# A change to a kernel

A Trainium2 kernel in raw Bass. Each change is traced through the code before it is run; then its result is given, and at the end why.

## The inputs

From the reference program:

~~~python
D_MODEL = 1024
BATCH = 1
SEQ = 1024
DEPTH = 1
CHUNK = 64
N_MIXERS = 3
N_HEADS = 16
HEAD_DIM = D_MODEL // N_HEADS
Q_BLOCK = 128
SG_CHUNK = 128
SG_WIDTH = D_MODEL
SG_GROUPS = 8
SG_GROUP_DIM = SG_WIDTH // SG_GROUPS
CONV_WIDTH = 31
D_FF = 4 * D_MODEL
N_A = (DEPTH + 2) // N_MIXERS
N_B = (DEPTH + 1) // N_MIXERS
N_C = DEPTH // N_MIXERS
EPS = 1e-6
D_MIX = D_MODEL
D_POOL = D_MIX // 4
POOL_WINDOWS = (2, 4, 8, 16)
N_POOL_GROUPS = len(POOL_WINDOWS)
POOL_GROUP = D_POOL // N_POOL_GROUPS
D_RWKV = D_MIX - D_POOL
HEAD_SIZE = 64
N_RWKV_HEADS = D_RWKV // HEAD_SIZE
D_DECAY_LORA = 64
D_AAA_LORA = 64
D_GATE_LORA = 128
D_RWKV_IN = 3 * D_RWKV + D_DECAY_LORA + D_AAA_LORA + D_GATE_LORA
D_IN = D_POOL + D_RWKV_IN
N_GROUPS = 4
EXPERTS_PER_GROUP = 8
N_EXPERTS = N_GROUPS * EXPERTS_PER_GROUP
TOP_K = 2
D_EXPERT = D_MODEL // 4
ROW_BLOCK = 128
LN_EPS = 1e-5
LNX_EPS = 64e-5
DEEPNORM_ALPHA = (2.0 * DEPTH) ** 0.25
DEEPNORM_BETA = (8.0 * DEPTH) ** -0.25
def setup_inputs(seed=0):
    out = dict(first_inputs(seed))
    for name, value in second_inputs(seed + 1).items():
        if name != "x":
            out[name + "_2"] = value
    return out
def setup_inputs(seed=0):
    import zlib
    import numpy as np
    out = dict(_drawn_inputs(seed))
    spreads = {}
    factors = {'norm_mix': 4.219,
     'fox_q_norm': 5.695,
     'fox_k_norm': 6.257,
     'a0_2': 4.622,
     'k_k_2': 23.644,
     'k_a_2': 3.193,
     'lnx_b_2': 28.92,
     'ln1_b_2': 3.768,
     'router_group_b_2': 4.998,
     'router_expert_b_2': 7.635,
     'ln2_b_2': 5.52,
     'w_up_2': 4.148,
     'lnx_g_2': 3.401}
    for name, (base, spread) in spreads.items():
        noise = np.random.default_rng([zlib.crc32(name.encode()), seed]).standard_normal(out[name].shape)
        drawn = base * np.exp(spread * noise) if base else spread * noise
        out[name] = __import__('jax').numpy.asarray(drawn.astype(out[name].dtype))
    for name, factor in factors.items():
        out[name] = (out[name] * factor).astype(out[name].dtype)
    return out
~~~

## The kernel

This version passes the check below. Parts that the changes do not touch are left out, as marked.

~~~python
from contextlib import ExitStack
import concourse.bass as bass
from concourse import mybir
F32 = mybir.dt.float32
BF16 = mybir.dt.bfloat16
I32 = mybir.dt.int32
U32 = mybir.dt.uint32
ALU = mybir.AluOpType
ACT = mybir.ActivationFunctionType
AX = mybir.AxisListType
P = 128
S = 1024
# ... lines 13 to 34 left out
    def sem(self, name):
        handle = self.stack.enter_context(self.nc.semaphore(f"{self.tag}_{name}"))
        USED.append(handle)
        return handle
# ... lines 39 to 106 left out
def stage_norm_qkv(nc, x, cols1, w_ada, w_f, b_f, w_qkv, qk_gain, main, xres, modc, cols, silu, hT, wf, fb, ss, f_rows, gates, norm, gain, ident):
# ... lines 108 to 118 left out
    BLOCKS_OF = {"c11": (0, 0), "c22": (1, 1), "c21": (1, 0), "c12": (0, 1)}
    SQUARES = ("c11", "c22", "c21", "c12")
    with Scope(nc, "qkv") as s:
# ... lines 122 to 167 left out
        with nc.Block() as block:
# ... lines 169 to 188 left out
            def _(pe):
                def product(c, i, name):
# ... lines 191 to 197 left out
                    t1, t2 = i * P, NB + i * P
# ... lines 199 to 203 left out
                    weights = {"m1": lambda k: hT[:, k, t1:t1 + P], "m2": lambda k: hT[:, HK + k, t1:t1 + P],
                               "m5": lambda k: S1[k][:, i * P:(i + 1) * P], "m6": lambda k: S2[k][:, i * P:(i + 1) * P],
                               "m7": lambda k: hT[:, k, t2:t2 + P], "m4": lambda k: hT[:, HK + k, t2:t2 + P],
# ... lines 207 to 214 left out
                def turn(r):
# ... lines 216 to 246 left out
                for r in range(KT):
                    turn(r)
# ... lines 249 to 251 left out
                for r in range(KT, 2 * KT):
                    turn(r)
# ... lines 254 to 280 left out
            def _(act):
                def squares(c, i, name):
# ... lines 283 to 286 left out
                    t2, n2 = BLOCKS_OF[name]
                    at = c * QN + n2 * HN
                    nc.scalar.activation(sq, main[:, i + 4 * t2, at:at + HN], ACT.Square).then_inc(squared, 1)
# ... lines 290 to 349 left out
            def _(dve):
# ... lines 351 to 370 left out
                def block_of(c, i, name):
                    t2, n2 = BLOCKS_OF[name]
                    at = c * QN + n2 * HN
                    return main[:, i + 4 * t2, at:at + HN]
# ... lines 375 to 377 left out
                def reduce_squares(c, i, name):
                    t2, n2 = BLOCKS_OF[name]
                    dve.wait_ge(squared, square_at(c, i, name))
                    h = (c * QN + n2 * HN) // HD
                    nc.vector.tensor_reduce(ss[:, i + 4 * t2, h:h + HPB], sq.rearrange("p (h d) -> p h d", d=HD),
# ... lines 383 to 549 left out
def stage_attention(nc, x, xres, qkv, norm, gain, tail, f_rows, w_ada, w_o, silu, ada_acc, ident, ident16, future16):
    first = attention_turns()
    with Scope(nc, "att") as s:
# ... lines 553 to 562 left out
        turn = s.ps("turn", [P, 2, NB])
# ... lines 564 to 578 left out
        with nc.Block() as block:
# ... lines 580 to 603 left out
            def _(pe):
                def turn_qk(p, r):
# ... lines 606 to 610 left out
                    for j in range(4):
                        last = nc.tensor.transpose(turn[:, 0, j * P:(j + 1) * P], qkv[:, 4 * (r % 2) + j, cols(r // 2, p)], ident[:])
# ... lines 613 to 634 left out
                def turn_p(g, c):
                    i = tile_of(g)
                    for h in range(2):
# ... lines 638 to 641 left out
                        for j in range(4 * c, min(4 * c + 4, i + 1)):
                            last = nc.tensor.transpose(turn[:, h, (j % 4) * P:(j % 4 + 1) * P],
# ... lines 644 to 659 left out
                def turn_r(p, half):
                    pe.wait_ge(spread, 2 * p + half + 1)
                    pe.wait_ge(left[0], first["r", p, half])
                    for n in range(4):
                        last = nc.tensor.transpose(turn[:, 0, n * P:(n + 1) * P], rwide[:, half, n, :], ident[:])
# ... lines 665 to 687 left out
            def _(dve):
# ... lines 689 to 705 left out
                def take_p(g, c):
# ... lines 707 to 710 left out
                    nc.vector.tensor_copy(probT[g % 2][:, 1, c * NB:c * NB + w], turn[:, 1, 0:w]).then_inc(left[1], 1)
# ... lines 712 to 755 left out
            def _(act):
                def take_qk(p, r):
                    act.wait_ge(turned[0], first["qk", p, r] + 1)
                    dst = qkv[:, 4 * (r % 2):4 * (r % 2) + 4, cols(r // 2, p)]
                    src = turn[:, 0, :].rearrange("p (a b) -> p a b", b=P)
# ... lines 761 to 764 left out
                def take_p(g, c):
# ... lines 766 to 769 left out
                    nc.scalar.copy(probT[g % 2][:, 0, c * NB:c * NB + w], turn[:, 0, 0:w]).then_inc(left[0], 1)
                def take_r(p, half):
# ... lines 772 to 774 left out
                    nc.scalar.copy(rT, turn[:, 0, :]).then_inc(left[0], 1)
# ... lines 776 to 825 left out
def finish_pass(nc, dve, C, gate, xres, t1, ended, base, copied):
# ... lines 827 to 852 left out
    yield from row(m5, t1 + 1, 1, at22)
# ... lines 854 to 856 left out
    yield from row(m1, t1, 0, at11)
# ... lines 858 to 860 left out
    yield from row(m4, t1 + 1, 0, at21)
# ... lines 862 to 865 left out
    yield from row(m3, t1, 1, at12)
def stage_out_mlp(nc, main, tail, early, w1, w2, w_head, xres, ada_acc, b_ada, cols, modc, gates, ones, ident):
# ... lines 868 to 872 left out
    with Scope(nc, "mlp") as s:
# ... lines 874 to 950 left out
        def last_user(place):
            users = []
            for n in range(2 * FPAIRS):
                users += [(n, name) for name in PRODUCTS]
                if 1 <= n <= 4:
                    users += [("turn", 2 * (n - 1)), ("turn", 2 * (n - 1) + 1)]
# ... lines 957 to 974 left out
        with nc.Block() as block:
# ... lines 976 to 1018 left out
            def _(pe):
# ... lines 1020 to 1024 left out
                def out_product(q, name):
# ... lines 1026 to 1028 left out
                    t1, t2 = 2 * q, 2 * q + 1
# ... lines 1030 to 1033 left out
                    rows, cols_of = {"m1": (main[:, t1, 0:NB], WO11), "m2": (main[:, t1, NB:D], WO21), "m5": (OS1, OT1),
                                     "m6": (OS2, OT2), "m7": (main[:, t2, 0:NB], WO12), "m4": (main[:, t2, NB:D], OT4),
# ... lines 1036 to 1040 left out
                def turn_h(half, c):
# ... lines 1042 to 1047 left out
                    else:
                        b = turn_bank(c)
                        read_before(("turn", c))
# ... lines 1051 to 1053 left out
                def read_before(place):
# ... lines 1055 to 1057 left out
                    if user[0] == "turn":
# ... lines 1059 to 1102 left out
                def down_product(g, j, name):
                    t1, t2 = ((2 * (g % 2) + e) * P for e in range(2))
# ... lines 1105 to 1109 left out
                    lhsT, rhs = {"m1": (raw(0, t1), weight(0, 0)), "m2": (raw(1, t1), weight(1, 0)),
                                 "m3": (S[:, 3 * P:4 * P], weight(1, 1)), "m4": (raw(1, t2), T[2]),
# ... lines 1112 to 1116 left out
                    for need in NEEDS.get(name, ()):
# ... lines 1118 to 1240 left out
            def _(dve):
# ... lines 1242 to 1296 left out
                def down_sums(g, j, i, x):
# ... lines 1298 to 1317 left out
                    else:
                        t1, t2 = ((2 * (g % 2) + e) * P for e in range(2))
                        A11, A12, A21, A22 = (hidden(2 * j + f)[:, t:t + P] for f, t in ((0, t1), (1, t1), (0, t2), (1, t2)))
# ... lines 1321 to 1350 left out
                def out_take(q, name):
# ... lines 1352 to 1357 left out
                    needs = {"u3": "u2", "u4": "u2", "c22": "u3", "c21": "u3", "c12": "u4"}.get(name)
# ... lines 1359 to 1456 left out
LEVELS = 6
# ... lines 1458 to 1461 left out
class Steps:
    def __init__(self, sem, names):
        self.sem, self.names = sem, names.split()
    def at(self, i, name):
        return i * len(self.names) + self.names.index(name) + 1
# ... lines 1467 to 1475 left out
def stage_pool(nc, main, tail, early, head_cols, pool_w, inv_count, lora_in, gate, xres, y_dram, ident, pre, A):
# ... lines 1477 to 1479 left out
    with Scope(nc, "pool") as s:
# ... lines 1481 to 1498 left out
        with nc.Block() as block:
# ... lines 1500 to 1521 left out
            def _(pe):
                def project(half, n):
                    b = place(half, n)
                    if half and b >= 4:
                        pe.wait_ge(x_taken, KT)
                    at = NB * (1 - half)
                    for k in range(KT):
                        last = nc.tensor.matmul(ps[:, b, :], lhsT=ws[:, n, k, :], rhs=xT[:, k, at:at + NB],
                                                start=(k == 0), stop=(k == KT - 1))
                    last.then_inc(mm, 1)
# ... lines 1532 to 1538 left out
                for n in GROUP_ORDER:
                    project(0, n)
# ... lines 1541 to 1547 left out
                for n in GROUP_ORDER:
                    project(1, n)
# ... lines 1550 to 1613 left out
                    nc.vector.scalar_tensor_tensor(out=dif[:, n, lo:(half + 1) * NB], in0=dst[:, PAD + lo:hi],
                                                   scalar=hc[:, 4 + n:5 + n], in1=z[:, n, PAD + lo:hi],
                                                   op0=ALU.mult, op1=ALU.subtract).then_inc(mapped, 1)
                for _ in finish_pass(nc, dve, copies, gate, xres, 6, ended, 0, lambda i: None):
                    pass
                nc.vector.memset(z[:, :, 0:PAD], 0.0).then_inc(cleared, 1)
                nc.vector.memset(acc[:, :, 0:PAD], 0.0).then_inc(cleared, 1)
                dve.wait_ge(ended, 15)
                dve.wait_ge(cleared, 2)
                dve.wait_ge(c_in, 48)
                for half in range(2):
                    for n in LORA:
                        lora_mix(half, n)
                    dve.wait_ge(lora, 2 * half + 2)
                    for n in POOLED:
                        pool_sums(half, n)
                        dve.wait_ge(mapped, 2 * half + POOLED.index(n) + 1)
def stage_rwkv(nc, ps, main, tail, early, pre, w_rkv, lora_up, ln_rows, lora_in, w_mix, ident):
    UT = 2 * P
    UNITS = PAIRS * WPAIRS
    NW = UT // WIN
    HALVES = P // WIN
    MID = WIN // 2 - 1
    TOP = LEVELS - 1
    with Scope(nc, "rwkv") as s:
        ws, up, par_all, gains, cst, head_of, keep = pre.ws, pre.up, pre.par_all, pre.gains, pre.cst, pre.head_of, pre.keep
        xT, mixT = main[:, :, 2 * D:3 * D], main[:, :, 0:D]
        halves = tail[:, 768:768 + UNITS * NPAR]
        rest_ka = tail[:, 1024:1024 + UNITS * NPAR]
        rk_all = tail[:, 1280:1280 + 2 * UNITS].rearrange("p (u h) -> p u h", h=2)
        causal = cst[:, 0:4, :].rearrange("p a b -> p (a b)")
        level = [cst[:, 4 + n, :] for n in range(LEVELS)]
        same_place = cst[:, 4 + LEVELS, :]
        Z = s.sb("Z", [P, 3, UT + 1])
        rkv = s.sb("rkv", [P, 3, UT])
        R, K, V = (rkv[:, n, :] for n in range(3))
        T0, LW, L, LM, SA, AG, RK, KK, SQ, EP, EN, EX = (
            early[:, n * UT:(n + 1) * UT] for n in range(12))
        ends = s.sb("ends", [P, NW + 1])
        fac_log = s.sb("fac_log", [P, NW])
        fac_exp = s.sb("fac_exp", [P, NW])
        fac_in = s.sb("fac_in", [P, NW - 1])
        n2 = s.sb("n2", [P, 2, 2])
        bon = s.sb("bon", [P, 2, 2])
        AR = early[:, 12 * UT:16 * UT].rearrange("p (a b c) -> p a b c", a=2, b=2)
        KB = s.sb("KB", [P, 2, 2, P])
        tm = s.sb("tm", [P, 2, 3, P])
        GM = tail[:, 1536:2560].rearrange("p (h w n c) -> p h w n c", h=2, w=2, n=4)
        TI = tail[:, 0:256].rearrange("p (u c) -> p u c", u=4)
        TX = tail[:, 256:512].rearrange("p (u c) -> p u c", u=4)
        XS = tail[:, 512:768].rearrange("p (u c) -> p u c", u=4)
        AW = tail[:, 2560:3072].rearrange("p (u a c) -> p u a c", u=4, a=2)
        GH = tail[:, 3072:3584].rearrange("p (u a c) -> p u a c", u=4, a=2)
        QT = s.sb("QT", [P, NW, WIN])
        ZT = s.sb("ZT", [P, NW, HS])
        ST = s.sb("ST", [P, NW, HS])
        STF = s.sb("STF", [P, HS])
        Y = s.sb("Y", [P, 2, 2, HS])
        YN = s.sb("YN", [P, 2, 2, HS])
        BV = s.sb("BV", [P, 2, 2, HS])
        stats = s.sb("stats", [P, 4, 6])
        mv = s.sb("mv", [P, 4, 2])
        rstd = s.sb("rstd", [P, 3, 4])
        def mixed(u):
            n = min(u, UNITS - 1)
            return mixT[:, 2 + n // WPAIRS, n % WPAIRS * UT:(n % WPAIRS + 1) * UT]
        w_in = [s.sem("w_in_r"), s.sem("w_in_k"), s.sem("w_in_v")]
# ... lines 1681 to 1692 stand in the diff
        dve_w = Steps(s.sem("dve_win"), "gb0 gb1 gb2 gb3 ab0 ab1 tx0_0 tx0 gk ti0_0 ti0 ti1 tx1_0 tx1_1 tx1 ti2 tx2_0 tx2_1 tx2 bon "
                      "ti3 tx3_0 tx3_1 tx3 ti4 tx4_0 tx4_1 tx4 tx5 "
                      "stf0 q st0 stf1 st1 stf2 st2 stf3 st3")
        pool_w = Steps(s.sem("pool_win"), "bv")
        pe_y = Steps(s.sem("pe_norm"), "back")
        act_y = Steps(s.sem("act_norm"), "y_root n0 n1 n2 n3")
        dve_y = Steps(s.sem("dve_norm"), "s0 s1 s2 s3 a0 a1 a2 a3 y_eps y_inv y_nb y_out")
        pool_y = Steps(s.sem("pool_norm"), "y_g y_bv")
        pool_a = Steps(s.sem("pool_make"), "rk")
        def units():
            return [(2 * h + w, w, h) for h in range(2) for w in range(2)]
        def rows(e):
            return slice(e * WIN, (e + 1) * WIN)
        def heads(h):
            return slice(h * HS, (h + 1) * HS)
        def places():
            return [(i, w, h, e) for i, w, h in units() for e in range(HALVES)]
        def crossed():
            return [(2 * h + w, w, h, e, e ^ h) for w in range(2) for h in range(2) for e in range(HALVES)]
        def quarters(w):
            return [(2 * h + w, h, e) for h in range(2) for e in range(HALVES)]
        def wait(eng, steps, unit, name):
            if not (isinstance(unit, int) and unit < 0):
                eng.wait_ge(steps.sem, steps.at(unit, name))
        def each_unit(eng, body, around_last=None):
            for q in range(-1, UNITS + 1):
                last = q % WPAIRS == WPAIRS - 1
                nxt = q + 1 < UNITS
                if q == UNITS and around_last:
                    around_last(0)
                body(q, 0 if last else (q % WPAIRS + 1) * UT, (q + 1) // WPAIRS if last and nxt else None, q > 0, 0 <= q < UNITS, nxt)
                if q == UNITS and around_last:
                    around_last(1)
        with nc.Block() as block:
            @block.sync
            def _(sp):
                for n in range(2):
                    sp.dma_start(main[:, :, D + n * NB:D + (n + 1) * NB], w_mix[n]).then_inc(mix_in, 16)
                for p in range(1, PAIRS):
                    for n in (1, 0, 2):
                        sp.wait_ge(pe_a.sem, pe_a.at((p - 1) * WPAIRS + WPAIRS - 1, "rkv"[n]))
                        sp.dma_start(ws[:, n, :, :], w_rkv[p][:, n, :, :]).then_inc(w_in[n], 16)
                        if n == 0:
                            sp.wait_ge(pe_a.sem, pe_a.at((p - 1) * WPAIRS + WPAIRS - 1, "g"))
                            sp.dma_start(up[:], lora_up[p]).then_inc(up_in, 16)
                sp.wait_ge(mix_in, 32)
                sp.wait_ge(pe_a.sem, pe_a.at(UNITS - 1, "g"))
                for n in range(2):
                    sp.dma_start(lora_in[:, n, :], ln_rows[n].partition_broadcast(P)).then_inc(rows_in, 16)
                sp.wait_ge(rows_in, 32)
            @block.tensor
            def _(pe):
                A_BANK, B_BANK = 6, 7
                def body(q, col, new_pair, prev, win, nxt):
                    u, y = q + 1, q - 1
                    def columns(k, part):
                        return xT[part, k, (col + NB) % S:(col + NB) % S + UT]
                    def decay_and_rate(unit):
                        if unit >= UNITS:
                            return
                        if unit and unit % WPAIRS == 0:
                            pe.wait_ge(up_in, 16 * (unit // WPAIRS))
                        for n in range(2):
                            last = nc.tensor.matmul(ps[:, 4 + n, 0:UT], lhsT=up[heads(n), n, :],
                                                    rhs=lora_in[heads(n), 0, bass.ds(unit % WPAIRS * UT, UT)], start=True, stop=True)
                        last.then_inc(pe_l.sem, 1)
                    def project_keys():
                        if new_pair:
                            pe.wait_ge(w_in[1], 16 * new_pair)
                        for k in range(KT):
                            last = nc.tensor.matmul(ps[:, B_BANK, 0:UT], lhsT=ws[:, 1, k, :], rhs=columns(k, slice(0, P)),
                                                    start=(k == 0), stop=(k == KT - 1))
                        last.then_inc(pe_a.sem, 1)
                    def project(n, halves):
                        if not nxt:
                            return
                        banks = (A_BANK, 4) if n == 0 else (B_BANK, 1)
                        if 0 in halves:
                            if new_pair:
                                pe.wait_ge(w_in[n], 16 * new_pair)
                            if n == 0:
                                wait(pe, act_a, u, "a")
                            else:
                                wait(pe, act_a, u, "g")
                                if win:
                                    wait(pe, act_w, q, "aw1")
                        for at in halves:
                            k, half = at // 2, at % 2
                            if n and at == 1:
                                wait(pe, dve_a, u, "n2")
                            for m in range(2):
                                last = nc.tensor.matmul(ps[heads(m), banks[half], 0:UT], lhsT=ws[heads(half), n, k, heads(m)],
                                                        rhs=columns(k, heads(half)), start=(k == 0), stop=(k == KT - 1))
                        if 2 * KT - 1 in halves:
                            last.then_inc(pe_a.sem, 1)
                    def gram(w):
                        for n in range(2):
                            at = (2 * w + n) * 2 * WIN
                            for i, h, e in quarters(w):
                                last = nc.tensor.matmul(ps[rows(e), 2 + h, at:at + 2 * WIN].rearrange("p (a b) -> p a b", a=2),
                                                        lhsT=KB[heads(h), w, 1 - n, rows(e)],
                                                        rhs=AR[heads(h), u % 2, :, w * P + e * WIN:w * P + (e + 1) * WIN],
                                                        start=True, stop=True)
                        return last
                    if win:
                        wait(pe, dve_a, q, "R")
                        wait(pe, dve_w, y, "st3")
                        for w in range(2):
                            for n, src in enumerate((AR[:, q % 2, 0, w * P:(w + 1) * P], KB[:, w, 1, :], KB[:, w, 0, :],
                                                     V[:, w * P:(w + 1) * P])):
                                last = nc.tensor.transpose(ps[:, w, n * P:(n + 1) * P], src, ident[:])
                        last.then_inc(pe_w.sem, 1)
                    if nxt:
                        if u < 2:
                            decay_and_rate(u)
                        if new_pair:
                            pe.wait_ge(up_in, 16 * new_pair)
                        wait(pe, act_a, u - 1, "v")
                        wait(pe, act_w, y, "y1")
                        nc.tensor.matmul(ps[:, B_BANK, UT:2 * UT], lhsT=up[:, 2, :], rhs=lora_in[:, 1, bass.ds(col, UT)],
                                         start=True, stop=True).then_inc(pe_a.sem, 1)
                        project_keys()
                    def sums_by_head(at, rows_of, factor):
                        for w in range(2):
                            for h in range(2):
                                for e in range(HALVES):
                                    last = nc.tensor.matmul(ps[rows(e), h, at + w:at + w + 1],
                                                            lhsT=rows_of[heads(h), w * P + e * WIN:w * P + (e + 1) * WIN],
                                                            rhs=factor[heads(h), h:h + 1], start=True, stop=True)
                        return last
                    def between(l):
# ... lines 1824 to 1829 stand in the diff
                                sums_by_head(0, RK, rk_all[:, q, :]).then_inc(pe_w.sem, 1)
# ... lines 1831 to 1839 stand in the diff
                        if l == 5:
                            if prev:
                                if nxt:
                                    wait(pe, dve_a, u, "n2")
                                elif win:
                                    wait(pe, dve_w, q, "bon")
                                wait(pe, pool_y, y, "y_bv")
                                for w in range(2):
                                    last = nc.tensor.transpose(ps[:, 5, w * P:(w + 1) * P], YN[:, w, :, :].rearrange("p h d -> p (h d)"),
                                                               ident[:])
                                last.then_inc(pe_y.sem, 1)
                            project(2, range(11, 13))
                    def behind(l):
                        if l == 1:
                            project(0, range(4, 7))
                        if l == 2:
                            project(0, range(10, 13))
                        if l == 3:
                            project(2, range(1, 4))
                        if l == 4:
                            project(2, range(8, 11))
                    for l in range(1, LEVELS):
                        if win:
                            wait(pe, dve_w, q, f"ti{l - 1}")
                            for i, w, h, e, to in crossed():
                                last = nc.tensor.matmul(ps[rows(to), 2 + h, w * WIN:(w + 1) * WIN], lhsT=GM[rows(e), h, w, 0, :],
                                                        rhs=TI[rows(e), i, :], start=True, stop=True)
                            last.then_inc(pe_w.sem, 1)
                            if l == 1:
                                wait(pe, act_w, q, "b3")
                                wait(pe, dve_w, q, "gk")
                                for i, w, h, e, to in crossed():
                                    last = nc.tensor.matmul(ps[rows(to), h, w * HS:(w + 1) * HS], lhsT=GM[rows(e), h, w, 2, :],
                                                            rhs=tm[rows(e), w, 2, heads(h)], start=True, stop=True)
                                last.then_inc(pe_w.sem, 1)
                        between(l)
                        if win:
                            wait(pe, act_w, q, f"x{l}")
                            if l == 1:
                                wait(pe, act_w, q, "tx_1")
                            else:
                                wait(pe, dve_w, q, f"tx{l - 1}")
                            if l == TOP and nxt:
                                wait(pe, dve_a, u, "r_z")
                            for i, w, h, e, at in crossed():
                                if l < TOP:
                                    last = nc.tensor.matmul(ps[rows(e), 2 + h, w * WIN:(w + 1) * WIN], lhsT=TX[rows(at), i, :],
                                                            rhs=XS[rows(at), i, :], start=True, stop=True)
                                else:
                                    last = nc.tensor.matmul(ps[rows(at), 4, i * WIN:(i + 1) * WIN], lhsT=XS[rows(at), i, :],
                                                            rhs=TX[rows(at), i, :], start=True, stop=True)
                            last.then_inc(pe_w.sem, 1)
                        behind(l)
                    project(2, range(13, 16))
                    if not win:
                        if nxt:
                            wait(pe, dve_a, u, "R")
                            for w in range(2):
                                last = gram(w)
                            last.then_inc(pe_a.sem, 1)
                        return
                    wait(pe, dve_w, q, f"tx{TOP}")
                    wait(pe, act_w, q, "aw1")
                    if prev:
                        wait(pe, dve_y, y, "y_out")
                    elif nxt:
                        wait(pe, dve_a, u, "n2")
                    for tile in range(2):
# ... lines 1908 to 1911 left out
                        last.then_inc(pe_w.sem, 1)
# ... lines 1913 to 1934 left out
                    def e_state(n):
# ... lines 1936 to 1938 left out
                        last.then_inc(pe_w.sem, 1)
# ... lines 1940 to 1944 left out
                    if nxt:
# ... lines 1946 to 1949 left out
                    wait(pe, act_w, q, "gh0")
                    e_from_v(0)
                    wait(pe, act_w, q, "gh1")
# ... lines 1953 to 1956 left out
                    last.then_inc(pe_w.sem, 1)
                    wait(pe, dve_w, q, "bon")
                    if nxt:
# ... lines 1960 to 1965 left out
                    last.then_inc(pe_w.sem, 1)
                    y_from_h(0)
                    e_from_h(0).then_inc(pe_w.sem, 1)
                    wait(pe, act_w, q, "z")
                    wait(pe, dve_w, y, "st3")
                    wait(pe, pe_w, q, "own0")
                    e_state(0)
                    e_from_v(1)
                    e_from_h(1).then_inc(pe_w.sem, 1)
# ... lines 1975 to 1978 left out
                    y_state(1).then_inc(pe_w.sem, 1)
                    if nxt:
                        wait(pe, dve_a, u, "R")
                        gram(0)
                    wait(pe, dve_w, q, "st1")
                    wait(pe, pe_w, q, "own1")
# ... lines 1985 to 1987 left out
                    y_from_h(1).then_inc(pe_w.sem, 1)
# ... lines 1989 to 1991 left out
                    if nxt:
                        gram(1).then_inc(pe_a.sem, 1)
                    wait(pe, pe_w, q, "own2")
                    y_state(2)
                    y_state(3).then_inc(pe_w.sem, 1)
# ... lines 1997 to 2009 left out
            def _(act):
                def body(q, col, new_pair, prev, win, nxt):
                    u, y = q + 1, q - 1
                    def make(*args, **kw):
                        if nxt:
# ... lines 2015 to 2019 left out
                    def x_out(l):
                        if win:
                            wait(act, pe_w, q, f"x{l}")
# ... lines 2023 to 2033 left out
                    if win:
                        wait(act, pe_w, q, "turn")
# ... lines 2036 to 2048 left out
                    if nxt:
                        wait(act, pe_a, u, "k")
                        copy(act_a, Z[:, 1, 1:], bank(7))
                        copy(act_a, mixed(u), ps[:, 7, UT:2 * UT])
                    if win:
                        wait(act, pe_w, q, "ak_v")
                        copy(act_w, AW[:].rearrange("p (h w) a d -> p h w a d", h=2)[:, :, :, 1, :],
                             ps[:, 0:2, 0:2 * HS].rearrange("p h (w d) -> p h w d", w=2))
                    if nxt:
# ... lines 2058 to 2066 left out
                    if nxt:
# ... lines 2068 to 2073 left out
                    if nxt:
                        wait(act, pe_a, u, "r")
# ... lines 2076 to 2083 left out
                    if nxt:
                        wait(act, pe_a, u, "v")
                        copy(act_a, Z[:, 2, 1:], bank(7))
                    if win:
                        for w in range(2):
                            wait(act, pe_w, q, f"gh{w}")
                            copy(act_w, GH[:].rearrange("p (h w) a d -> p h w (a d)", w=2)[:, :, w, :],
                                 ps[:, 4 - 2 * w:6 - 2 * w, 0:P])
                        wait(act, pe_w, q, "z")
                        copy(act_w, ZT[:].rearrange("p (w e) d -> p w e d", e=HALVES),
                             ps[:, 0:HALVES, 0:2 * HS].rearrange("p e (w d) -> p w e d", w=2))
                        for w in range(2):
                            wait(act, pe_w, q, ("y_half", "y")[w])
# ... lines 2097 to 2102 left out
            def _(pool):
                def body(q, col, new_pair, prev, win, nxt):
# ... lines 2105 to 2120 left out
                    if nxt:
# ... lines 2122 to 2125 left out
            def _(dve):
# ... lines 2127 to 2135 left out
                def body(q, col, new_pair, prev, win, nxt):
                    u, y = q + 1, q - 1
                    def make(need, ins_of, *args, **kw):
                        if nxt:
# ... lines 2140 to 2145 left out
                                wait(dve, dve_y, y, need)
                            ins_of(*args, **kw).then_inc(dve_y.sem, 1)
                    def window(need, ins_of, *args, **kw):
                        if win:
                            if need:
                                wait(dve, dve_w, q, need)
                            ins_of(*args, **kw).then_inc(dve_w.sem, 1)
                    def get(steps, unit, name, exists):
                        if exists:
                            wait(dve, steps, unit, name)
                    def t_in(l):
                        if l < TOP:
                            get(pe_w, q, f"t{l}", win)
                            window(None, put, by_head(TI), block_of[l],
                                   ps[:, 2:4, 0:2 * WIN].rearrange("p h (w t) -> p h w t", w=2))
                            window(f"ti{l}", nc.vector.transpose, tail[:, 256:384], tail[:, 0:128])
                            for e in range(2):
                                window(None, nc.vector.transpose, tail[rows(1 - e), 384:512], tail[rows(e), 128:256])
                        else:
                            get(pe_w, q, f"u{l}", win)
                            window(f"tx{l - 1}", put, by_head(TX), block_of[l],
                                   ps[:, 4, 0:4 * WIN].rearrange("p (h w t) -> p h w t", h=2, w=2))
                    def col_of(n, table=par_all):
                        at = min(u, UNITS - 1) * NPAR + n
                        return table[:, at:at + 1]
                    get(pe_a, q, "gram", win)
                    if win:
                        wait(dve, dve_a, q, "n2")
                    for w in range(2):
                        for h in range(2):
                            window(None, stt, out=GM[:, h, w, 0:2, :].rearrange("p a b -> p (a b)"),
                                   in0=ps[:, 2 + h, 4 * w * WIN:(4 * w + 2) * WIN],
                                   scalar=n2[:, w, h:h + 1], in1=causal[:, 0:2 * WIN], op0=ALU.mult, op1=ALU.mult)
                    first = (TX[:, 0:2, :], XS[:, 2:4, :])
                    for h in range(2):
                        window("gb3", tt, first[h], GM[:, h, :, 0, :], level[0].unsqueeze(1).to_broadcast([P, 2, WIN]), ALU.mult)
                    for h in range(2):
                        window(f"ab{h}", tt, first[h], first[h], same_place.unsqueeze(1).to_broadcast([P, 2, WIN]), ALU.add)
                    window(None, tt, GM[:, :, :, 2:4, :].rearrange("p h w a b -> p (h w) (a b)"),
                           ps[:, 2:4, :].rearrange("p h (w a) -> p (h w) a", w=2)[:, :, 2 * WIN:4 * WIN],
                           causal[:, 2 * WIN:4 * WIN].unsqueeze(1).to_broadcast([P, 4, 2 * WIN]), ALU.mult)
                    window("tx0_0", nc.vector.transpose, tail[:, 0:128], tail[:, 256:384])
                    window("tx0", nc.vector.transpose, tail[:, 128:256], tail[:, 640:768])
                    get(act_w, y, "y1", prev)
                    for n in range(4):
                        norm(None, nc.vector.bn_stats, stats[:, n, :], Y[:, n // 2, n % 2, :])
                    for n in range(4):
                        norm("s3" if n == 0 else None, nc.vector.bn_aggr, mv[:, n, :], stats[:, n, :])
                    norm("a3", ts, rstd[:, 0, :], mv[:, :, 1], LNX_EPS, None, ALU.add)
                    get(act_a, u, "a", nxt)
                    make(None, ts, LW[:], LW[:], 0.5 * DECAY, 0.5 * DECAY, ALU.mult, ALU.add)
                    make("lw", nc.vector.tensor_tensor_scan, L[:], keep[:], LW[:], 0.0, ALU.mult, ALU.add)
                    t_in(1)
                    make("scan", tt, windows(LM), windows(L), windows(L)[:, :, MID:MID + 1].to_broadcast([P, NW, WIN]), ALU.subtract)
                    make("lm", tt, EX[:], LM[:], LW[:], ALU.subtract)
                    make("lm", copy, ends[:, 1:NW + 1], windows(LM)[:, :, WIN - 1])
                    make("ends", tt, fac_log[:], ends[:, 0:NW], windows(L)[:, :, MID], ALU.add)
                    make("fac", copy, ends[:, 0:1], ends[:, NW:NW + 1])
                    if new_pair is not None:
                        wait(dve, dve_a, u - 1, "carry")
                        nc.vector.memset(Z[:, :, 0:1], 0.0).then_inc(zeroed, 1)
                        dve.wait_ge(zeroed, new_pair + 1)
                    get(act_a, u, "k", nxt)
                    make(None, tt, T0[:], Z[:, 1, 0:UT], Z[:, 1, 1:], ALU.subtract)
                    get(pool_a, q, "rk", win and nxt)
                    make("k_d", stt, out=K, in0=T0[:], scalar=col_of(MU_K), in1=Z[:, 1, 1:], op0=ALU.mult, op1=ALU.add)
                    t_in(2)
                    get(act_a, u, "kk", nxt)
                    make(None, tt, K, K, AG[:], ALU.mult)
                    get(pe_w, q, "bonus", win)
                    get(pool_w, y, "bv", win and prev)
                    window(None, copy, bon[:].rearrange("p w h -> p h w"), ps[:, 0:2, 0:2])
                    get(pe_a, u, "kk_sum", nxt)
                    get(act_w, q, "b3", win and nxt)
                    make(None, ts, n2[:].rearrange("p w h -> p h w"), ps[:, 0:2, 2:4], 2.0, 2e-24, ALU.mult, ALU.max)
                    make("sq_max", rec, n2[:].rearrange("p w h -> p (w h)"), n2[:].rearrange("p w h -> p (w h)"))
                    get(act_y, y, "y_root", prev)
                    norm(None, rec, rstd[:, 1, :], rstd[:, 1, :])
                    norm("y_inv", stt, out=rstd[:, 2, :], in0=mv[:, :, 0], scalar=-1.0, in1=rstd[:, 1, :], op0=ALU.mult, op1=ALU.mult)
                    t_in(3)
                    get(act_a, u, "r", nxt)
                    make(None, tt, Z[:, 0, 1:], ps[:, 4, 0:UT], Z[:, 0, 1:], ALU.add)
                    make("r_z", tt, T0[:], Z[:, 0, 0:UT], Z[:, 0, 1:], ALU.subtract)
                    t_in(4)
                    make("r_d", stt, out=R, in0=T0[:], scalar=col_of(MU_R), in1=Z[:, 0, 1:], op0=ALU.mult, op1=ALU.add)
                    make(None, stt, out=SA[:], in0=SA[:], scalar=1.0, in1=KK[:], op0=ALU.add, op1=ALU.mult)
                    if prev:
                        gate_then_out = mixed(y)
                        wait(dve, act_a, y, "g")
                        wait(dve, pe_y, y, "back")
                        norm(None, stt, out=gate_then_out, in0=ps[:, 5, 0:UT], scalar=par_all[:, y * NPAR + LNX_B:y * NPAR + LNX_B + 1],
                             in1=gate_then_out, op0=ALU.add, op1=ALU.mult)
                    t_in(5)
                    get(act_a, u, "ex", nxt)
                    get(pe_w, q, "turn", win)
                    make(None, stt, out=AR[:, u % 2, 0, :], in0=KK[:], scalar=-1.0, in1=EX[:], op0=ALU.mult, op1=ALU.mult)
                    make("sakk", tt, KB[:, :, 1, :], tiles(SA), tiles(EN), ALU.mult)
                    make("k_a", tt, KB[:, :, 0, :], K.rearrange("p (w t) -> p w t", w=2), tiles(EN), ALU.mult)
                    get(dve_a, q, "fac_in", win)
                    window(None, ts, STF[:], ST[:, 0, :], fac_in[:, 0:1], None, ALU.mult)
                    get(act_a, u, "v", nxt)
                    make(None, tt, Z[:, 2, 1:], ps[:, 1, 0:UT], Z[:, 2, 1:], ALU.add)
                    make("v_z", tt, T0[:], Z[:, 2, 0:UT], Z[:, 2, 1:], ALU.subtract)
                    make("v_d", stt, out=V, in0=T0[:], scalar=col_of(MU_V), in1=Z[:, 2, 1:], op0=ALU.mult, op1=ALU.add)
                    make("r", tt, AR[:, u % 2, 1, :], R, EP[:], ALU.mult)
                    get(pe_w, q, "q", win)
                    window(None, tt, QT[:].rearrange("p (w e) t -> p w e t", e=HALVES),
                           ps[:, 2:2 + HALVES, 0:2 * WIN].rearrange("p e (w t) -> p w e t", w=2),
                           AR[:, q % 2, 1, :].rearrange("p (w e t) -> p w e t", w=2, e=HALVES), ALU.add)
                    def state_in(n):
                        get(pe_w, q, f"e{n}", win)
                        window(f"stf{n}", stt, out=ST[:, n + 1, :], in0=ps[:, (4, 0)[n // HALVES] + n % HALVES, 0:HS],
                               scalar=fac_in[:, n:n + 1], in1=STF[:], op0=ALU.mult, op1=ALU.add)
                        if n + 1 < NW - 1:
                            window(f"st{n}", ts, STF[:], ST[:, n + 1, :], fac_in[:, n + 1:n + 2], None, ALU.mult)
                    state_in(0)
                    state_in(1)
                    make("v", copy, Z[:, :, 0:1], Z[:, :, UT:UT + 1])
                    state_in(2)
                    if new_pair is not None or not nxt:
                        window("st2", nc.vector.memset, STF[:], 0.0)
                        get(pe_w, q, "e3", win)
                        window(None, nc.vector.memset, ST[:, 0, :], 0.0)
                    else:
                        window("st2", ts, STF[:], ST[:, NW - 1, :], fac_exp[:, 0:1], None, ALU.mult)
                        get(pe_w, q, "e3", win)
                        window("stf3", stt, out=ST[:, 0, :], in0=ps[:, HALVES - 1, 0:HS], scalar=fac_exp[:, 0:1], in1=STF[:],
                               op0=ALU.mult, op1=ALU.add)
                    get(act_a, u, "fac", nxt)
                    make(None, copy, fac_in[:], fac_exp[:, 1:NW])
                nc.vector.memset(ends[:], 0.0).then_inc(cleared, 1)
                nc.vector.memset(ST[:], 0.0).then_inc(cleared, 1)
                ts(halves, par_all[:], 0.5, None, ALU.mult).then_inc(cleared, 1)
                ts(rest_ka, par_all[:], -0.5, 1.0, ALU.mult, ALU.add).then_inc(cleared, 1)
                tt(rk_all, head_of[:].unsqueeze(1).to_broadcast([P, UNITS, 2]),
                   par_all[:].rearrange("p (u n) -> p u n", n=NPAR)[:, :, R_K:R_K + 1].to_broadcast([P, UNITS, 2]),
                   ALU.mult).then_inc(cleared, 1)
                dve.wait_ge(cleared, 5)
                each_unit(dve, body)
                dve.wait_ge(dve_y.sem, dve_y.at(UNITS - 1, "y_out"))
def layer_norm_steps(nc, dve, src, stats, mv, g_row, b_row, n, done, root_ready, rooted):
    for c in range(2):
        done(nc.vector.bn_stats(stats[:, c, :], src[:, c * NB:(c + 1) * NB]))
# ... lines 2289 to 2321 left out
def stage_mix_route(nc, ps, mixT, ws, rows, hres, h_dram, w_router, b_router, counts_in, tok_of_row, routing, w_gu, w_d, gu, dn,
# ... lines 2323 to 2327 left out
    with Scope(nc, "mixr") as s:
# ... lines 2329 to 2338 left out
        both = s.sb("both", [P, TT, EXPERTS])
# ... lines 2340 to 2353 left out
        with nc.Block() as block:
# ... lines 2355 to 2368 left out
            def _(pe):
# ... lines 2370 to 2374 left out
                def turn(t):
# ... lines 2376 to 2411 left out
                for t in range(1, TT):
# ... lines 2413 to 2416 left out
                    turn(t - 1)
# ... lines 2418 to 2425 left out
                turn(TT - 1)
# ... lines 2427 to 2537 left out
def stage_experts_combine(nc, h_dram, w_gu, w_d, gu, dn, xg, over, tok_of_row, routing, y_dram, room, rows, diag, hres, dest, wgt, ln_rows,
# ... lines 2539 to 2541 left out
    with Scope(nc, "ex") as s:
# ... lines 2543 to 2559 left out
        px, pg, ph, py = (ps[:, 2 * n:2 * n + 2, :] for n in range(4))
# ... lines 2561 to 2582 left out
        with nc.Block() as block:
# ... lines 2584 to 2672 left out
            def _(pe):
# ... lines 2674 to 2693 left out
                def p_turn_x(b, n, turn):
                    pe.wait_ge(x_in[n], 16 * turn)
                    pe.wait_ge(pipe.x_taken, b + 1)
                    turn_x(pipe, b, n)
                def p_up(b, n, turn):
                    pe.wait_ge(w_in[n], 32 * turn)
# ... lines 2700 to 2769 left out
            def _(act):
# ... lines 2771 to 2785 left out
                def p_take_y(b, n, turn):
                    act.wait_ge(pipe.downed, b + 3)
                    act.wait_ge(y_out[n % 2], 16 * turn)
# ... lines 2789 to 2826 left out
            def _(dve):
# ... lines 2828 to 2843 left out
                def p_take_y(b, n, turn):
                    dve.wait_ge(pipe.downed, b + 3)
                    dve.wait_ge(y_out[n % 2], 16 * turn)
# ... lines 2847 to 3077 left out
    I = {k: np.asarray(v) for k, v in inputs.items()}
# ... lines 3079 to 3098 left out
~~~

## The check

Each version is built for the chip and then run in the instruction-level simulator with its race detector on. The run must end, and the outputs must be finite and agree with the reference within bounds. A version can fail by a data race, a semaphore race, a deadlock, NaN or inf, wrong values, a read of memory that it has not written, or a refusal by the build. The simulator fills memory that was never written with NaN and refuses most reads of bytes that still belong to an earlier tile.

## Change 1, to the kernel above

~~~diff
--- before.py
+++ after.py
@@ -1681,12 +1681,12 @@
         mixed_first, rows_in = s.sem("mixed_first"), s.sem("rows_in")
         up_in, cleared, zeroed, mix_in = s.sem("up_in"), s.sem("cleared"), s.sem("zeroed"), s.sem("mix_in")
         pe_l = Steps(s.sem("pe_lora"), "wa")
-        pe_a = Steps(s.sem("pe_make"), "g k kk_sum r v gram")
+        pe_a = Steps(s.sem("pe_make"), "g k r kk_sum v gram")
         act_a = Steps(s.sem("act_make"), "w a k g ag kk_sq kk ep en ex fac r v")
         dve_a = Steps(s.sem("dve_make"), "lw scan lm lx ends fac ends_on k_d k k_a sq_max n2 "
                       "r_z r_d r sakk A B K v_z v_d v R carry fac_in")
-        pe_w = Steps(s.sem("pe_win"), "turn x1 ak_v t1 x2 bonus t2 " +
-                     " ".join(f"x{l} t{l}" for l in range(3, TOP)) + f" x{TOP} u{TOP} gh0 gh1 q z own0 "
+        pe_w = Steps(s.sem("pe_win"), "turn x1 ak_v t1 x2 t2 x3 bonus t3 " +
+                     " ".join(f"x{l} t{l}" for l in range(4, TOP)) + f" x{TOP} u{TOP} gh0 gh1 q z own0 "
                      "e0 own1 e1 y_half e2 own2 e3 y")
         act_w = Steps(s.sem("act_win"), "tmkv aw0 aw0_0 aw0_1 b0 b1 b2 b3 tx_0 tx_1 x1 aw1 " + " ".join(f"x{l}" for l in range(2, LEVELS)) +
                       " gh0 gh1 z y0 y1")
@@ -1824,6 +1824,9 @@
                         if l == 1:
                             project(0, range(0, 4))
                         if l == 2:
+                            project(0, range(7, 10))
+                        if l == 3:
+                            project(0, range(13, 16))
                             if win:
                                 wait(pe, act_w, q, "aw1")
                                 wait(pe, pool_a, q, "rk")
@@ -1831,9 +1834,6 @@
                             if nxt:
                                 wait(pe, act_a, u, "kk_sq")
                                 sums_by_head(2, SQ, head_of).then_inc(pe_a.sem, 1)
-                            project(0, range(7, 10))
-                        if l == 3:
-                            project(0, range(13, 16))
                             project(2, range(0, 1))
                         if l == 4:
                             project(2, range(4, 8))
~~~

### Trace

1. Hunks in order.
- Hunk 1a: `pe_a` goes from "g k kk_sum r v gram" to "g k r kk_sum v gram".
- Hunk 1b: `pe_w` has "bonus" moved from between x2 and t2 to between x3 and t3. The joined range starts at 4.
- Hunk 2: in `between(2)`, `project(0, range(7, 10))` becomes the only work (banks 6 and 4).
- Hunk 3: `between(3)` runs `project(0, range(13, 16))`, then both head sums (banks 0 and 1, columns 0-1 and 2-3), then `project(2, range(0, 1))` (bank 7).

2. Do the PE increments match the `pe_w` table? With TOP = 5 the list is turn=1, x1=2, ak_v=3, t1=4, x2=5, t2=6, x3=7, bonus=8, t3=9, x4=10, t4=11, x5=12, u5=13, gh0=14. Level 1 issues x1, ak_v, t1. Level 2 issues x2, t2. Level 3 issues x3, the RK sum, t3. Levels 4 and 5 follow. The total per unit is unchanged, so `at(i, name)` strides stay right.

3. And `pe_a`? g and k come before the levels. `2 * KT - 1 in halves` (KT = 8) fires at index 15, in `between(3)`, giving r=3. Next the SQ sum gives kk_sum=4, `project(2, range(13, 16))` gives v=5, and gram=6. At q=-1 the window part is skipped but these six still occur in that order. At the last window `nxt` is false, so no `pe_a` increment comes from the sums or `project`. The table agrees.

4. Is the index coverage of `project(0, ...)` intact? 0-3, 4-6, 7-9, 10-12, 13-15: each once, in order. `project(2, ...)` is 0, 1-3, 4-7, 8-10, 11-12, 13-15 as before.

5. Can later sums deadlock with DVE? DVE runs `t_in(2)`, which waits t2, then waits "bonus", then kk_sum, then `t_in(3)`. PE needs `ti2` for x3. `ti2` is the first put of `t_in(2)`, ahead of the bonus wait. The bonus is issued before PE waits for act_w x3 and dve_w tx2. So t2 → ti2 → x3 → bonus → bon → n2 → t_in(3) has no cycle.

6. PE's own waits in `between(3)`: aw1 is an ACT step before x2, already passed for t2. For pool_a rk, DVE waits it before overwriting K, ahead of `t_in(2)`, when win and nxt. DVE waits act_a kk after `t_in(2)` and before the bonus; kk_sq precedes kk, and neither can need the later DVE steps that follow bonus.

7. Could ACT, ahead of x_out(2), need bon, n2, y_inv or y_nb, now later? All of those follow `t_in(2)` on DVE, which needs t2 and therefore ACT's x2. Such an order would have stalled already. An ACT or Pool wait placed directly on bonus or kk_sum lies in left-out lines; none is printed.

8. Banks 0 and 1: what else touches them near level 3? The turn readers end at b3, waited at level 1. The ak_v reader ends at aw1, waited before the RK sum. `project(2)` enters bank 1 only at index 1, after `wait(pe, dve_a, u, "n2")`, in `behind(3)`, still after the sums. DVE reads columns 0-1 after bonus and 2-3 after kk_sum. Could DVE's bon read collide with PE's SQ sum in the same banks? The RK sum increments, then PE waits kk_sq and writes columns 2-3 while DVE may be reading columns 0-1. The adjacency of the two sums is not altered by the diff, but the timing is: kk_sq is long done, and DVE may now be waiting at bonus. Is there an ordering line? DVE waits "bonus" and reads `ps[:, 0:2, 0:2]`; PE has no wait on bon before `sums_by_head(2, ...)`.

9. Did the earlier placement order that pair otherwise? Formerly DVE stood at `t_in(2)`, which waits t2, issued after both sums. MATMULs complete in program order, so t2 implied kk_sum had finished before DVE read bon. Now DVE's t2 wait passes before x3, and between bonus and kk_sum nothing holds DVE. kk_sum writes banks 0 and 1, all four quadrants, with DVE reading the same bank × quadrant. The Trainium skill's PSUM page makes any TensorE write against a VectorE read there a collision, disjoint columns included.

10. Does another DVE wait before the read cover kk_sum? `get(act_a, u, "kk", nxt)` covers ACT work, and `get(pool_w, y, "bv", ...)` covers the earlier unit. Neither is kk_sum. The kk_sum wait stands one line after the `bon` copy is issued. The pair is live whenever win and nxt, from q=0.

11. Accumulation state: `start=True` of the sums clears bits only in banks 0 and 1, where no group is open; project(0) is in 6 and 4.

12. Forecast: counts and progress hold, but the removed t2 ordering leaves the SQ sums in banks 0 and 1 unordered with the DVE bon read. A PSUM bank conflict is expected first.

Verdict before the run: it fails with a data race (chance of passing: 13 in 100).

### Result

The version failed with a data race.

~~~text
PsumBankConflict: PSUM bank conflict (core 0): DVE READ(mixing_ps) and the earlier PE WRITE(mixing_ps) both use PSUM bank 0, partitions 0-31, and nothing orders them: the earlier instruction is PE instruction #4337 and engine DVE is only synchronized with PE instructions through #4332.
Prior Instruction I-13636 :  PE Matmult out=[dt.float32@mixing_ps_set+3:[[4096, 64], [1, 1]]] in=[dt.float32@pre_head_of_set:[[2, 64], [1, 1]], dt.float32@all_early_set+2176:[[4096, 64], [1, 64]]] start_tensor_calc=True stop_tensor_calc=True tile_size=(64, 64) tile_position=(0, 0) 
Current Instruction I-23205 : DVE TensorCopy wait:S[rwkv_pe_win]>=8 out=[dt.float32@rwkv_bon_set:[[4, 128], [1, 2], [2, 2]]] in=[dt.float32@mixing_ps_set:[[4096, 128], [512, 2], [1, 2]]]  update:S[rwkv_dve_win]++1
~~~

## Trying a fix

Steps 8 to 10 found this: PE instruction #4337 is the SQ sum into `mixing_ps` bank 0, and the DVE `bon` copy waited only for `rwkv_pe_win` 8, PE #4332. The copy needs the kk_sum wait before it, which adds no PE wait.

~~~diff
--- before.py
+++ after.py
@@ -2215,6 +2215,6 @@
                     get(pe_w, q, "bonus", win)
                     get(pool_w, y, "bv", win and prev)
+                    get(pe_a, u, "kk_sum", nxt)
                     window(None, copy, bon[:].rearrange("p w h -> p h w"), ps[:, 0:2, 0:2])
-                    get(pe_a, u, "kk_sum", nxt)
                     get(act_w, q, "b3", win and nxt)
                     make(None, ts, n2[:].rearrange("p w h -> p h w"), ps[:, 0:2, 2:4], 2.0, 2e-24, ALU.mult, ALU.max)
~~~

Both head sums end before DVE reads banks 0 and 1, and PE's next write there waits for `n2` or `bon`. No count changes. PE reaches kk_sum without `bon`: it needs `ti2`, `aw1`, the Pool `rk` and `kk_sq`, all free of the moved wait. The remaining risk lies in left-out ACT or Pool lines that overwrite `SQ` or `RK` and leaned on t2 following the sums; this is judged the smaller likelihood. Chance of passing: 84 in 100.

The patched version passed the check.

The run confirms that the moved `kk_sum` wait closes the reported conflict, and no second fault showed; the patched version was not run on a chip. The patch cures the fault and keeps the hunks of the change, which were run only together. The `bon` copy and the SQ sums may no longer overlap, and that overlap was the collision. The printed lines show `aw1`, `rk` and `kk_sq` free of the moved wait: where `nxt` is true DVE has already waited for `rk` in a window, for `t2`, which PE issues after `x2` and so after `aw1`, and for `kk`, which follows `kk_sq`. That no left-out ACT or Pool line overwrites `SQ` or `RK` too early rests on the simulator's pass.

## Why change 1 failed

The deciding rule is in the Trainium skill's PSUM page: TensorE writing while VectorE reads one bank and quadrant collides even at disjoint columns, can give wrong reads and raises an error. Before the change both sums preceded t2, for which `t_in(2)` waits ahead of the copy. A chip would be exposed on any schedule where the two accesses overlap (not run).

The trace in hindsight. Steps 8 to 10 decided it, and all three hold on the missing order: step 8 asks for the ordering line, step 9 finds what had supplied it, and step 10 that no other DVE wait does.

The step values in steps 2 and 3 recount correctly, `bonus` = 8 among them. Step 8's "The turn readers end at b3" and "kk_sq is long done" lean on ACT lines that are left out. Step 7 says that of its own doubt.

The pass of the patched version settles the deadlock doubts of steps 5 to 7 in the simulator, as it keeps the same PE order and the same tables.

To carry over. When PE matmuls move past a semaphore step on which another engine waits, list every PSUM access that the old wait covered without naming it. Compare by bank and quadrant, since disjoint columns of one bank and quadrant still collide.
